# A change to a kernel

A Trainium2 kernel in raw Bass. Each change is traced through the code before it is run; then its result is given, and at the end why.

## The inputs

From the reference program:

~~~python
D_MODEL = 1024
BATCH = 1
SEQ = 512
DEPTH = 1
DEC_BATCH = 8
DEC_SEQ = 1
PAST_LEN = 256
PAGE_SIZE = 128
MIX_WIDTH = D_MODEL
SB_WIDTH = MIX_WIDTH // 2
SSM_WIDTH = MIX_WIDTH - SB_WIDTH
SB_HEAD_DIM = 64
SB_HEADS = SB_WIDTH // SB_HEAD_DIM
SB_BIAS_LO = -7.0
SB_BIAS_HI = -4.0
SSM_GROUP = 16
SSM_GROUPS = SSM_WIDTH // SSM_GROUP
SSM_STATE = 64
IN_WIDTH = 3 * SB_WIDTH + SSM_WIDTH
MEM_TOKENS = 256
MEM_HEADS = 4
MEM_HEAD_DIM = D_MODEL // MEM_HEADS
D_FF = ((8 * D_MODEL // 3 + 127) // 128) * 128
CONV_W = 3
BLOCK_Q = 128
EPS = 1e-6
DT_MIN = 1e-3
DT_MAX = 1e-1
kernel_name = "hymba_s5_stickbreaking_memxattn_convffn_step"
~~~

The reference program's inputs, by name, type and shape:

~~~text
x_prompt: float32 [1, 512, 1024]
x_sample: float32 [8, 1, 1024]
cache_sb_k: float32 [1, 20, 128, 8, 64]
cache_sb_v: float32 [1, 20, 128, 8, 64]
page_table: int32 [8, 2]
state_ssm_re: float32 [1, 8, 32, 64]
state_ssm_im: float32 [1, 8, 32, 64]
state_conv: float32 [1, 8, 2, 2816]
cache_mem_k: float32 [1, 8, 256, 4, 256]
cache_mem_v: float32 [1, 8, 256, 4, 256]
mem_prompt: float32 [1, 256, 1024]
g_mix: float32 [1, 1024]
w_in: float32 [1, 1024, 2048]
sb_bias: float32 [1, 8]
lam_re: float32 [1, 32, 64]
lam_im: float32 [1, 32, 64]
log_dt: float32 [1, 32]
b_re: float32 [1, 32, 64, 16]
b_im: float32 [1, 32, 64, 16]
c_re: float32 [1, 32, 16, 64]
c_im: float32 [1, 32, 16, 64]
d_skip: float32 [1, 512]
w_glu: float32 [1, 512, 512]
b_glu: float32 [1, 512]
g_sb_out: float32 [1, 512]
g_ssm_out: float32 [1, 512]
w_out: float32 [1, 1024, 1024]
g_mem_q: float32 [1, 1024]
g_mem_kv: float32 [1, 1024]
w_mq: float32 [1, 1024, 1024]
w_mk: float32 [1, 1024, 1024]
w_mv: float32 [1, 1024, 1024]
w_mo: float32 [1, 1024, 1024]
g_ffn: float32 [1, 1024]
w_gate: float32 [1, 1024, 2816]
w_up: float32 [1, 1024, 2816]
conv_w: float32 [1, 3, 2816]
conv_b: float32 [1, 2816]
w_down: float32 [1, 2816, 1024]
g_final: float32 [1024]
~~~

## The kernel

This version passes the check below. Parts that the changes do not touch are left out, as marked.

~~~python
from contextlib import ExitStack, contextmanager
import numpy as np
import concourse.bass as bass
from concourse import mybir
F32 = mybir.dt.float32
F32R = mybir.dt.float32r
I32 = mybir.dt.int32
ALU = mybir.AluOpType
ACT = mybir.ActivationFunctionType
AX = mybir.AxisListType
P = 128
D = 1024
KT = D // P
TP = 512
NS = 8
T = TP + NS
HALF = T // 2
EPS = 1e-6
SBW = 512
AT = SBW // P
HEADS = 8
DH = 64
PAGES = 2
PAIRS = 16
GP = 32
CH = 4
NCH = TP // CH
MT = 256
MH = 4
ROWS = NS * MH
FF = 2816
FT = FF // P
DOWN_CHUNKS = (8, 8, 6)
N_U, N_Q, N_K, N_V, N_GLU, N_MK, N_MV, N_OUT, N_MQ, N_MO, N_GU, N_DOWN, N_END = (
# ... lines 35 to 39 left out
COL = {}
# ... lines 41 to 44 left out
NCOL = _at
TWO_PI_INV = float(np.float32(1.0 / (2.0 * np.pi)))
ROUND = 12582912.0
TWO_PI_A = 6.28125
TWO_PI_B = 0.0019350051879882812
TWO_PI_C = float(2.0 * np.pi - 6.28125 - 0.0019350051879882812)
HALF_PI = float(np.pi / 2)
PI_IN = 3.1415925
class Order:
    def __init__(self, eng, sem):
        self.eng, self.sem, self.count = eng, sem, 0
    def done(self, ins):
        ins.then_inc(self.sem, 1)
        self.count = self.count + 1
        self.eng.wait_ge(self.sem, self.count)
    @contextmanager
    def loop(self, turns, per_turn):
        start = self.count
        with self.eng.Fori(0, turns) as i:
            self.count = i * per_turn + start
            yield i
        self.count = start + turns * per_turn
def build(nc, xT, memT, wblk, cols_d, bc_d, dskip_d, consts_d, pages_d, kpool, vpool, kmem, vmem,
# ... lines 68 to 71 left out
    def sem(name):
        return ctx.enter_context(nc.semaphore(name))
    def sbuf(where, name, shape, dt=F32):
        return where.enter_context(nc.sbuf_tensor(name, shape, dt))
    with ctx:
# ... lines 77 to 124 left out
        memx = mv[:, :, :].rearrange("p a (b t) -> p (a b) t", t=MT)
# ... lines 126 to 131 left out
        kpg = sbuf(att, "kpg", [P, 4, SBW])
        vpg = sbuf(att, "vpg", [P, 4, SBW])
        qbd = sbuf(att, "qbd", [P, AT, NS, 2])
        dz = sbuf(att, "dz", [P, 4, PAGES * NS * HEADS])
# ... lines 136 to 158 left out
        pj = ctx.enter_context(nc.psum_tensor("pj", [P, 4, 512], F32))
        aux = ctx.enter_context(nc.psum_tensor("aux", [P, 4, 512], F32))
# ... lines 161 to 165 left out
        mem_loaded = sem("mem_loaded")
        raw_loaded = [sem(f"raw_loaded{i}") for i in range(4)]
        kpg_loaded = [sem(f"kpg_loaded{i}") for i in range(4)]
# ... lines 169 to 215 left out
        capped = sem("capped")
# ... lines 217 to 220 left out
        a_exp = sem("a_exp")
# ... lines 222 to 224 left out
        qbd_ready = sem("qbd_ready")
        dscore_pg = sem("dscore_pg")
        dsoft_log = sem("dsoft_log")
        dz_ready = sem("dz_ready")
# ... lines 229 to 267 left out
        y_scaled = sem("y_scaled")
        def col(name, i=0, n=1):
            return cols[:, COL[name] + i:COL[name] + i + n]
        def h0(part, k):
            return col("h0_im" if part else "h0_re", NS * k, NS)
        def halves(ap):
            return ap.rearrange("p (a t) -> p a t", a=2)
        def slot(e):
            return pj[:, 2 * (e % 2):2 * (e % 2) + 2, 0:HALF]
        def raw_count(n, i=0, step=4):
            return 16 * (n // 4 + 1) + i * (16 * step // 4)
        REGION = [(0, 0, 512), (1, 128, 512), (2, 256, 512), (1, 0, 128)]
        def at(h, i, q0):
            bank, a, b = REGION[i]
            t = aux if h % 2 == 0 else pj
            return t[:, bank, a + q0 - 128 * i:b]
        def sp_at(h, i, q0):
            bank, a, b = REGION[i]
            return sp[:, h % 2, 512 * bank + a + q0 - 128 * i:512 * bank + b]
        def spans(h):
            t = aux if h % 2 == 0 else pj
            flat = t[:, :, :].rearrange("p b c -> p (b c)")
            return [(flat[:, a:b], sp[:, h % 2, a:b]) for a, b in ((0, 1024), (1280, 1536))]
        def o_bank(pair):
            return (aux if pair % 2 == 0 else pj)[:, 3, :]
        block = ctx.enter_context(nc.Block())
        @block.sync
        def _(sp_eng):
            eng = sp_eng
            def load_block(n):
                if n >= 4:
                    eng.wait_ge(lo_done, n - 3)
                eng.dma_start(w_raw[:, n % 4, :], wblk[n]).then_inc(raw_loaded[n % 4], 16)
            def load_blocks(first, last):
                with eng.Fori(0, (last - first) // 4) as i:
                    for s in range(4):
                        eng.wait_ge(lo_done, first + s - 3 + i * 4)
                        eng.dma_start(w_raw[:, (first + s) % 4, :], wblk[i * 4 + (first + s)]).then_inc(
                            raw_loaded[(first + s) % 4], 16)
# ... lines 307 to 323 left out
            eng.wait_ge(y_done, 5)
            eng.dma_start(memx, memT).then_inc(mem_loaded, 16)
            eng.wait_ge(pages_loaded, 16)
            def load_page(n, tile, pool, loaded):
                page = eng.value_load(page_ids[0:1, n:n + 1], min_val=0, max_val=pool.shape[0] - 1)
                eng.dma_start(tile[:, n % 4, :], pool[bass.ds(page, 1)].rearrange("a p n -> (a p) n")).then_inc(
                    loaded[n % 4], 16)
# ... lines 331 to 333 left out
            for n in range(4, NS * PAGES):
                eng.wait_ge(dscore_pg, n - 3)
                load_page(n, kpg, kpool, kpg_loaded)
            load_block(20)
# ... lines 338 to 347 left out
            def load_kmem(b):
                eng.dma_start(kmd[:, b % 3, :], kmem[b]).then_inc(kmd_loaded[b % 3], 16)
            def load_vmem(b):
                eng.dma_start(vmd[:, b % 2, :], vmem[b]).then_inc(vmd_loaded[b % 2], 16)
# ... lines 352 to 371 left out
        def _(pool):
            order = Order(pool, pool_order)
            def low(n, i=0):
                pool.wait_ge(hi_done, n + 1 + i * 4)
                nc.gpsimd.tensor_tensor(w_lo[:, n % 2, :], w_raw[:, n % 4, :], w_hi[:, n % 2, :].bitcast(F32),
                                        ALU.subtract).then_inc(lo_done, 1)
# ... lines 378 to 385 left out
            for i in range(CH):
# ... lines 387 to 398 left out
                low(4 + 3 * i)
                nc.gpsimd.tensor_scalar(qi, qi, -1.0, 0.0, ALU.mult, ALU.add).then_inc(q_built, 1)
                low(5 + 3 * i)
            for n in range(15, 18):
                low(n)
            def mask(h):
                diag = sp[:, h % 2, :].rearrange("p (b c) -> p b c", c=640)[:, :, 0:P]
                nc.gpsimd.affine_select(out=diag, in_=diag, compare_op=ALU.is_gt, fill=0.0, base=0,
                                        pattern=[[0, 3], [1, P]], channel_multiplier=-1)
                last = sp[:, h % 2, 512:512 + P]
                return nc.gpsimd.affine_select(out=last, in_=last, compare_op=ALU.is_gt, fill=0.0, base=0,
                                               pattern=[[1, P]], channel_multiplier=-1)
            for h in range(HEADS + 1):
# ... lines 412 to 414 left out
                if h >= 1:
                    pool.wait_ge(a_exp, h)
                    mask(h - 1).then_inc(a_masked, 1)
            with pool.Fori(0, (N_END - N_MK) // 4) as i:
# ... lines 419 to 421 left out
        def _(pe):
            def three(parts, first, last):
                for out, s_hi, s_lo, m_hi_, m_lo_ in parts:
                    pe.matmul(out, s_hi, m_hi_, start=first, stop=False)
                    pe.matmul(out, s_hi, m_lo_, start=False, stop=False)
                    ins = pe.matmul(out, s_lo, m_hi_, start=False, stop=last)
                return ins
            def wide_three(out, stationary, moving, first, last):
                pe.matmul(out, stationary[0], moving[0], start=first, stop=False, skip_group_check=True)
                pe.matmul(out, stationary[0], moving[1], start=False, stop=False, skip_group_check=True)
                return pe.matmul(out, stationary[1], moving[0], start=False, stop=last, skip_group_check=True)
            def weight(n, kt, width=P):
                return (w_hi[:, n % 2, kt * width:(kt + 1) * width], w_lo[:, n % 2, kt * width:(kt + 1) * width])
            def ready(n, e, i=0):
                pe.wait_ge(lo_done, n + 1 + i * 4)
                if e >= 2:
                    pe.wait_ge(evacuated, e - 1 + i * 4)
            def project(n, e, i=0, split_from=None):
                ready(n, e, i)
                for kt in range(KT):
                    if split_from is not None:
                        pe.wait_ge(h_split, split_from + kt + 1)
                    hi, lo = weight(n, kt)
                    ins = three([(slot(e)[:, a, :], hi, lo, halves(h_hi[:, kt, :])[:, a, :],
                                  halves(h_lo[:, kt, :])[:, a, :]) for a in range(2)], kt == 0, kt == KT - 1)
                ins.then_inc(block_done, 1)
            def feature_sums(bank, widths):
                at_ = 0
                for b, w in enumerate(widths):
                    ins = pe.matmul(aux[:, bank + b, 0:w], ones, acc[:, at_:at_ + w], start=True, stop=True)
                    at_ += w
                return ins
# ... lines 454 to 457 left out
            for i in range(4):
                pe.matmul(aux[:, 2, i:i + 1], acc[:, P * i:P * (i + 1)], ones[:, 0:1], start=True, stop=True)
            ins = pe.matmul(aux[0:NS, 2, 4:5], acc[:, TP:T], ones[:, 0:1], start=True, stop=True)
            ins.then_inc(stats_done, 1)
            for n in range(1, 4):
# ... lines 463 to 475 left out
            for k in range(PAIRS):
                out = aux[:, 0, GP * k:GP * (k + 1)]
                pe.matmul(out, wtre[:, k].rearrange("p j g -> p (j g)"), cmat[:, 0, k, :], start=True, stop=False)
                ins = pe.matmul(out, wtim[:, k].rearrange("p j g -> p (j g)"), ncim[:, k, :], start=False, stop=True)
            ins.then_inc(kernel_done, 1)
            def chunk_states(b):
# ... lines 482 to 486 left out
                if b >= 2:
                    pe.wait_ge(v_read, b - 1)
                for part, w2 in enumerate((w2re, w2im)):
                    for r in range(4):
                        k = 4 * b + r
                        ins = pe.matmul(aux[:, 2 * (b % 2) + part, P * r:P * (r + 1)], w2[:, k, :], u2[:, k, :],
                                        start=True, stop=True)
                ins.then_inc(v_done, 1)
            for n in range(N_Q, N_V):
# ... lines 496 to 498 left out
            pe.wait_ge(v_read, 3)
            for part, w2 in enumerate((w2re, w2im)):
                for k in range(PAIRS):
                    ins = pe.matmul(aux[:, 0, P * part + NS * k:P * part + NS * (k + 1)], w2[:, k, :],
                                    u_last[:, k, :], start=True, stop=True)
            ins.then_inc(vs_done, 1)
            for n in range(N_V, N_GLU):
                pair, part = divmod(n - N_V, 2)
                ready(n, N_V + pair)
                for tt in range(4):
                    bank = 2 * (pair % 2) + tt // 2
                    for j in range(4):
                        kt = 4 * part + j
                        hi, lo = weight(n, j, 2 * P)
                        h = (h_hi[:, kt, P * tt:P * (tt + 1)], h_lo[:, kt, P * tt:P * (tt + 1)])
                        wide_three(pj[:, bank, 2 * P * (tt % 2):2 * P * (tt % 2 + 1)], h, (hi, lo),
                                   kt == 0 and tt % 2 == 0, kt == KT - 1)
                for j in range(4):
                    kt = 4 * part + j
                    ins = wide_three(aux[0:NS, 1, 2 * P * pair:2 * P * (pair + 1)],
                                     (h_hi[:, kt, TP:T], h_lo[:, kt, TP:T]), weight(n, j, 2 * P),
                                     kt == 0 and pair == 0, kt == KT - 1)
                ins.then_inc(block_done, 1)
            pe.wait_ge(states_done, 4)
            pe.wait_ge(q_built, CH)
            pe.wait_ge(v_read, 4)
            pe.wait_ge(vs_read, 1)
            pe.wait_ge(vtail_read, 1)
            for a in range(4):
                for r in range(4):
                    k = 4 * a + r
                    out = aux[:, a, P * r:P * (r + 1)]
                    pe.matmul(out, qre[:, k].rearrange("p i g -> p (i g)"), sre3[:, k, 0:NCH], start=True, stop=False)
                    pe.matmul(out, qim[:, k].rearrange("p i g -> p (i g)"), sim3[:, k, 0:NCH], start=False, stop=False)
                    ins = pe.matmul(out, mt[:, k, :], u2[:, k, :], start=False, stop=True)
                ins.then_inc(y_done, 1)
            pe.wait_ge(evacuated, N_V + 2)
            for k in range(PAIRS):
                out = pj[0:GP, 0, NS * k:NS * (k + 1)]
                pe.matmul(out, qre[:, k, 0, :], h0(0, k), start=True, stop=False)
                pe.matmul(out, qim[:, k, 0, :], h0(1, k), start=False, stop=False)
                ins = pe.matmul(out, mt[:, k, 0:GP], u_first[:, k, :], start=False, stop=True)
            ins.then_inc(y_done, 1)
            def scores(h):
                pair, r0 = h // 2, DH * (h % 2)
                if h == 0:
                    pe.wait_ge(gelu_done, 1)
                    pe.wait_ge(evacuated, 16)
                if h >= 2:
                    pe.wait_ge(a_exp, h - 1)
                for i in range(4):
                    ins = pe.matmul(at(h, i, P * i), kT[r0:r0 + DH, pair, P * i:P * (i + 1)],
                                    qT[r0:r0 + DH, pair, P * i:TP], start=(i < 3), stop=(i == 3),
                                    skip_group_check=True)
                ins.then_inc(qk_done, 1)
            def cumulate(h):
                pe.wait_ge(soft_masked, h + 1)
                for i in range(4):
                    for j in range(i, 4):
                        ins = pe.matmul(at(h, i, P * j), ntri if i == j else nones, sp_at(h, j, P * j),
                                        start=False, stop=(j == 3), skip_group_check=True)
                ins.then_inc(cum_done, 1)
            def values(h):
                pair, r0 = h // 2, DH * (h % 2)
                pe.wait_ge(a_masked, h + 1)
                if h % 2 == 0 and pair >= 2:
                    pe.wait_ge(o_read, pair - 1)
                for i in range(4):
                    ins = pe.matmul(o_bank(pair)[r0:r0 + DH, P * i:TP], vtok[:, i, DH * h:DH * (h + 1)],
                                    sp_at(h, i, P * i), start=(i == 0), stop=(i == 3), skip_group_check=True)
                ins.then_inc(av_done, 1)
            scores(0)
            for h in range(HEADS + 1):
                if h >= 1:
                    values(h - 1)
                if h + 1 < HEADS:
                    scores(h + 1)
                if h < HEADS:
                    cumulate(h)
            def dcol(t, b, pair):
                at_ = (t * NS + b) * HEADS + 2 * pair
                return slice(at_, at_ + 2)
            pe.wait_ge(qbd_ready, 1)
            pe.wait_ge(a_exp, 7)
            for n in range(NS * PAGES):
                b, t = n // PAGES, n % PAGES
                pe.wait_ge(kpg_loaded[n % 4], 16 * (n // 4 + 1))
                for pair in range(AT):
                    ins = pe.matmul(aux[:, 0, dcol(t, b, pair)], kpg[:, n % 4, P * pair:P * (pair + 1)],
                                    qbd[:, pair, b, :], start=True, stop=True)
                ins.then_inc(dscore_pg, 1)
            pe.wait_ge(acc_added, 12)
            pe.matmul(aux[:, 2, 0:MT], ones, acc[:, 0:MT], start=True, stop=False)
            pe.matmul(aux[:, 2, 0:MT], ones, acc[:, MT:2 * MT], start=False, stop=True).then_inc(stats_done, 1)
            for g in range(2):
                pe.wait_ge(lo_done, N_GLU + g + 1)
                for j in range(2):
                    e = N_GLU + 2 * g + j
                    pe.wait_ge(evacuated, e - 1)
                    if e == N_GLU:
                        pe.wait_ge(y_split, AT)
                        pe.wait_ge(a_exp, HEADS)
                    if e == N_GLU + 1:
                        pe.wait_ge(o_read, 4)
                    for kt in range(AT):
                        hi, lo = (w[:, j * P:(j + 1) * P] for w in weight(N_GLU + g, kt, 2 * P))
                        ins = three([(slot(e)[:, a, :], hi, lo, halves(h_hi[:, AT + kt, :])[:, a, :],
                                      halves(h_lo[:, AT + kt, :])[:, a, :]) for a in range(2)],
                                    kt == 0, kt == AT - 1)
                ins.then_inc(block_done, 1)
            pe.wait_ge(dsp_ready, 1)
            W = NS * HEADS
            pe.matmul(aux[:, 0, P:P + W], ntri, dz[:, 1, 0:W], start=True, stop=False)
            pe.matmul(aux[:, 0, P:P + W], nones, dz[:, 1, W:2 * W], start=False, stop=True)
            pe.matmul(aux[:, 0, P + W:P + 2 * W], ntri, dz[:, 1, W:2 * W], start=True, stop=True).then_inc(
                dcum_done, 1)
            pe.wait_ge(da_ready, 1)
            for n in range(NS * PAGES):
                b, t = n // PAGES, n % PAGES
                pe.wait_ge(vpg_loaded[n % 4], 16 * (n // 4 + 1))
                for pair in range(AT):
                    ins = pe.matmul(aux[:, 1, P * t + (b * AT + pair) * 2:P * t + (b * AT + pair) * 2 + 2],
                                    vpg[:, n % 4, P * pair:P * (pair + 1)], dz[:, 3, dcol(t, b, pair)],
                                    start=True, stop=True)
                ins.then_inc(dav_pg, 1)
            pe.wait_ge(acc_added, 16)
            pe.wait_ge(root_done, 2)
            feature_sums(2, (HALF, HALF)).then_inc(stats_done, 1)
            pe.wait_ge(m_split, KT)
            with pe.Fori(0, 2) as i:
                for s in range(4):
                    n, e = N_MK + s, N_MK + 2 + s
                    ready(n, e, i)
                    for kt in range(KT):
                        hi, lo = weight(n, kt)
                        ins = three([(slot(e)[:, 0, 0:MT], hi, lo, m_hi[:, kt, :], m_lo[:, kt, :])],
                                    kt == 0, kt == KT - 1)
                    ins.then_inc(block_done, 1)
# ... lines 637 to 639 left out
            with pe.Fori(0, 2) as i:
                for s in range(4):
                    n = N_MV + s
                    pe.wait_ge(lo_done, n + 1 + i * 4)
                    if s % 2 == 0:
                        pe.wait_ge(evacuated, i * 4 + (N_MV + 2) if s == 2 else i * 3 + (N_MV + 1))
                    pair, part = divmod(s, 2)
                    for tt in range(2):
                        for j in range(4):
                            kt = 4 * part + j
                            m = (m_hi[:, kt, P * tt:P * (tt + 1)], m_lo[:, kt, P * tt:P * (tt + 1)])
                            ins = wide_three(pj[:, 2 * pair, 2 * P * tt:2 * P * (tt + 1)], m,
                                             weight(n, j, 2 * P), kt == 0 and tt == 0, kt == KT - 1)
                    ins.then_inc(block_done, 1)
            pe.wait_ge(h_split, 16)
# ... lines 655 to 660 left out
            with pe.Fori(0, 2) as i:
                for s in range(4):
                    project(N_MQ + s, N_MQ + 2 + s, i, split_from=16 if s == 0 else None)
            def mem_scores(h):
                if h == 0:
                    pe.wait_ge(evacuated, N_MO + 2)
                    pe.wait_ge(root_done, 5)
                if h >= 2:
                    pe.wait_ge(p_exp, 4 * (h - 1))
                for qt in range(4):
                    for dd in range(2):
                        ins = pe.matmul(aux[:, 2 * (h % 2) + qt // 2, MT * (qt % 2):MT * (qt % 2 + 1)],
                                        qm[:, 2 * h + dd, P * qt:P * (qt + 1)], mkT[:, 2 * h + dd, :],
                                        start=(dd == 0), stop=(dd == 1))
                ins.then_inc(s_done, 1)
            def window(f, row):
                at_ = ROWS * (row // MH) + ROWS - 1 - row
                return qz[f // 4][:, f % 4, at_:at_ + ROWS]
            def decode_values(b):
                pe.wait_ge(vmd_loaded[b % 2], 16 * (b // 2 + 1))
                for h in range(MH):
                    row = MH * b + h
                    for t in range(2):
                        flat = pz[:, t].rearrange("p c w -> p (c w)")
                        at_ = ROWS * row + ROWS - 1 - row
                        ins = pe.matmul(pj[0:ROWS, 1, 0:MT], flat[:, at_:at_ + ROWS],
                                        vmd[:, b % 2, D * t + MT * h:D * t + MT * (h + 1)],
                                        start=(row == 0 and t == 0), stop=(row == ROWS - 1 and t == 1),
                                        skip_group_check=True)
                ins.then_inc(vmd_used, 1)
# ... lines 691 to 763 left out
        def _(act):
            order = Order(act, act_order)
            def high(n, i=0, step=4):
                act.wait_ge(raw_loaded[n % 4], raw_count(n, i, step))
                if n >= 2:
                    act.wait_ge(block_done, n - 1 + i * step)
                nc.scalar.activation(w_hi[:, n % 2, :], w_raw[:, n % 4, :], ACT.Copy).then_inc(hi_done, 1)
            def square(src, width, j, i=0, per=0):
                if not (isinstance(j, int) and j == 0):
                    act.wait_ge(acc_added, j + i * per)
                nc.scalar.activation(sq[:, 0:width], src, ACT.Square).then_inc(sq_ready, 1)
            def root(group, out, src, features):
                act.wait_ge(stats_done, group + 1)
                nc.scalar.activation(out, src, ACT.Sqrt, scale=1.0 / features, bias=eps_col).then_inc(root_done, 1)
            def split_high(kt, gain):
                nc.scalar.activation(h_hi[:, kt, :], x[:, kt, :], ACT.Copy, scale=col(gain, kt)).then_inc(
                    h_hi_done, 1)
            eps_col = EPS
            sums01 = aux[:, 0:2, 0:HALF]
            sums23 = aux[:, 2:4, 0:HALF]
            act.wait_ge(cols_loaded, 16)
            nc.scalar.activation(sm[:, 8, :], col("log_dt", 0, PAIRS), ACT.Exp).then_inc(dt_done, 1)
            act.wait_ge(angle_done, 1)
            nc.scalar.activation(sm[:, 11, :], sm[:, 9, :], ACT.Exp)
            nc.scalar.activation(sm[:, 14:16, :], sm[:, 12:14, :], ACT.Sin).then_inc(polar_done, 1)
            for kt in range(KT):
                act.wait_ge(x_loaded[kt // 2], 16)
                split_high(kt, "g_mix")
                square(x[:, kt, :], T, kt)
                if kt < 2:
                    high(kt)
# ... lines 795 to 797 left out
            act.wait_ge(stats_done, 1)
            nc.scalar.activation(rinv_col[:, 0:4], aux[:, 2, 0:4], ACT.Sqrt, scale=1.0 / D, bias=eps_col)
            nc.scalar.activation(rinv_col[0:NS, 4:5], aux[0:NS, 2, 4:5], ACT.Sqrt, scale=1.0 / D, bias=eps_col)
            root(0, halves(rinv[:, :]), sums01, D)
            for n in range(3, 6):
# ... lines 803 to 810 left out
            for q in range(4):
                rows = slice(GP * q, GP * (q + 1))
                for j in range(2):
                    ins = nc.scalar.activation(
# ... lines 815 to 817 left out
                    u_first[0:GP, :, :].rearrange("p (a q) b -> p a q b", q=4)[:, :, q, :],
                    uT[rows, :, TP:T], ACT.Copy)
            ins.then_inc(u2_act, 1)
            act.wait_ge(kernel_done, 1)
            act.wait_ge(k0_added, 1)
            act.wait_ge(mt_zeroed, 1)
            mt4 = mt[:, :, :].rearrange("p k (i g) -> p k i g", i=CH)
            for lag in range(CH):
                r = GP * (CH - 1 - lag)
                src = (dskip[r:r + GP] if lag == 0 else
                       aux[r:r + GP, 0, :].rearrange("p (k g) -> p k g", k=PAIRS))
                for j in range(CH - lag):
                    ins = nc.scalar.activation(mt4[GP * j:GP * (j + 1), :, j + lag, :], src, ACT.Copy)
            ins.then_inc(mt_built, 1)
            for n in range(6, 18):
                high(n)
            act.wait_ge(y_done, 5)
            act.wait_ge(ssm_out_done, 2)
            yT4 = yT[:, :, 0:TP].rearrange("p a (c i) -> p a c i", i=CH)
            for q in range(4):
                rows = slice(GP * q, GP * (q + 1))
                for i in range(CH):
                    nc.scalar.activation(yT4[rows, :, :, i], aux[GP * i:GP * (i + 1), :, P * q:P * (q + 1)],
                                         ACT.Gelu_apprx_tanh)
                ins = nc.scalar.activation(
                    yT[rows, :, TP:T], pj[0:GP, 0, 0:PAIRS * NS].rearrange("p (a q b) -> p a q b", a=4, q=4)[:, :, q],
                    ACT.Gelu_apprx_tanh)
            ins.then_inc(gelu_done, 1)
            act.wait_ge(gelu_done, 1)
            act.wait_ge(block_done, N_GLU)
            for a in range(AT):
                nc.scalar.activation(h_hi[:, AT + a, :], yT[:, a, :], ACT.Copy).then_inc(y_hi_done, 1)
            def soft(h):
                act.wait_ge(capped, h + 1)
                for _, run in spans(h):
                    ins = nc.scalar.activation(run, run, ACT.Exp, bias=col("sb_bias", h))
                order.done(ins)
                for _, run in spans(h):
                    ins = nc.scalar.activation(run, run, ACT.Ln, bias=1.0)
                ins.then_inc(soft_log, 1)
            soft(0)
            for h in range(HEADS):
                if h + 1 < HEADS:
                    soft(h + 1)
                act.wait_ge(cum_done, h + 1)
                for src, run in spans(h):
                    ins = nc.scalar.activation(run, src, ACT.Exp, bias=col("sb_bias", h))
                ins.then_inc(a_exp, 1)
            act.wait_ge(mem_loaded, 16)
            for g in range(4):
                square(memx[:, 2 * g:2 * g + 2, :].rearrange("p a t -> p (a t)"), 2 * MT, 8 + g)
            act.wait_ge(dz_ready, 1)
            order.done(nc.scalar.activation(dz[:, 1, :], dz[:, 1, :], ACT.Exp))
            nc.scalar.activation(dz[:, 1, :], dz[:, 1, :], ACT.Ln, bias=1.0).then_inc(dsoft_log, 1)
            root(1, rinv_m[:, :], aux[:, 2, 0:MT], D)
            for m in range(AT):
                act.wait_ge(block_done, N_GLU + m // 2 + 1)
                nc.scalar.activation(slot(m), slot(m), ACT.Sigmoid, bias=col("b_glu", m)).then_inc(sig_done, 1)
                if m % 2 == 1:
                    high(N_MK + m // 2)
            for kt in range(KT):
                act.wait_ge(m_scaled, kt + 1)
                nc.scalar.activation(m_hi[:, kt, :], memx[:, kt, :], ACT.Copy).then_inc(m_hi_done, 1)
            act.wait_ge(da_arg, 1)
            nc.scalar.activation(dz[:, 3, :], dz[:, 2, :], ACT.Exp).then_inc(da_ready, 1)
            act.wait_ge(evacuated, N_GLU + AT)
            for a in range(AT):
                square(yT[:, a, :], T, 12 + a)
            root(2, halves(rinv[:, :]), sums23, SBW)
            act.wait_ge(dav_read, 1)
            for a in range(AT):
                square(osb[:, a, :], T, 16 + a)
            for n in range(N_MK + 2, N_MV + 2):
                high(n)
            act.wait_ge(mix_scaled, AT)
            root(3, halves(rinv[:, :]), sums01, SBW)
            act.wait_ge(block_done, N_MK)
            for s in range(8):
                kt = (AT + s) % KT
                act.wait_ge(mix_scaled, s + 1)
                src = yT if kt >= AT else osb
                nc.scalar.activation(h_hi[:, kt, :], src[:, kt % AT, :], ACT.Copy).then_inc(h_hi_done, 1)
                high(N_MV + 2 + s)
            def residual(base, j0):
                with act.Fori(0, 2) as i:
                    for s in range(4):
                        high(base + 2 + s, i)
                        act.wait_ge(evacuated, base + 3 + s + i * 4)
                        square(x[:, i * 4 + s, :], T, j0 + s, i, 4)
            def next_norm(group, gain, free):
                act.wait_ge(block_done, free)
                for kt in range(KT):
                    split_high(kt, gain)
                    if kt == 1:
                        root(group, halves(rinv[:, :]), sums01, D)
# ... lines 913 to 917 left out
            def mem_exp(h):
                act.wait_ge(smax_done, h + 1)
                if h >= 2:
                    act.wait_ge(pt_done, 2 * (h - 1))
                for qt in range(4):
                    nc.scalar.activation(prob[:, h % 2, qt, :],
                                         aux[:, 2 * (h % 2) + qt // 2, MT * (qt % 2):MT * (qt % 2 + 1)], ACT.Exp,
                                         bias=stat[:, h % 2, 0, qt:qt + 1],
                                         accum_out=stat[:, h % 2, 1, qt:qt + 1]).then_inc(p_exp, 1)
            mem_exp(0)
            mem_exp(1)
            act.wait_ge(drow_max, 1)
            nc.scalar.activation(drow[:, :], pj[0:ROWS, 3, 0:MT], ACT.Exp, bias=dstat[:, 0:1],
                                 accum_out=dstat[:, 1:2]).then_inc(drow_exp, 1)
            for h in range(MH):
                for kt in range(2):
                    act.wait_ge(pt_done, 2 * h + kt + 1)
                    nc.scalar.activation(probT[:, kt, :], pj[:, 0, :], ACT.Copy).then_inc(pt_copied, 1)
                    if h + kt == 0:
                        act.wait_ge(dp_turned, 1)
                        act.wait_ge(z_cleared, 1)
                        nc.scalar.activation(pz[:, :, :, ROWS - 1], pj[:, 2, 0:2 * ROWS].rearrange(
                            "p (t c) -> p t c", t=2), ACT.Copy).then_inc(dp_copied, 1)
                if h + 2 < MH:
                    mem_exp(h + 2)
                if h == MH - 1:
                    act.wait_ge(vmd_used, NS)
                    nc.scalar.activation(drow[:, :], pj[0:ROWS, 1, 0:MT], ACT.Copy).then_inc(do_rows, 1)
                act.wait_ge(o_done, h + 1)
                nc.scalar.activation(h_hi[:, 2 * h:2 * h + 2, 0:TP], pj[:, 2:4, :], ACT.Copy).then_inc(o_hi, 1)
            act.wait_ge(do_turned, 1)
            do_tiles = pj[:, 0, 0:2 * ROWS].rearrange("p (d b h) -> p h d b", d=2, h=MH)
            nc.scalar.activation(h_hi[:, :, TP:T].rearrange("p (h d) b -> p h d b", d=2), do_tiles,
                                 ACT.Copy).then_inc(do_hi, 1)
            residual(N_MO, 28)
            next_norm(5, "g_ffn", N_GU)
            with act.Fori(0, FT // 2) as i:
                for c in range(2):
# ... lines 956 to 959 left out
                    nc.scalar.activation(conv[:, c, :], gate[:, c, 2:T + 2], ACT.Identity,
                                         scale=cols[:, bass.ds(i * 2 + (COL["conv_w2"] + c), 1)],
                                         bias=cols[:, bass.ds(i * 2 + (COL["conv_b"] + c), 1)]
                                         ).then_inc(tap2_done, 1)
                    high(n + 2, i)
# ... lines 965 to 978 left out
        def _(dve):
            order = Order(dve, dve_order)
            tt, ts, stt = nc.vector.tensor_tensor, nc.vector.tensor_scalar, nc.vector.scalar_tensor_tensor
            def add_square(j, first, width=T, group=0, i=0, per=0):
                dve.wait_ge(sq_ready, j + 1 + i * per)
                if first:
                    if group:
                        dve.wait_ge(stats_done, group)
                    nc.vector.tensor_copy(acc[:, 0:width], sq[:, 0:width]).then_inc(acc_added, 1)
                else:
                    dve.wait_ge(acc_added, j + i * per)
                    tt(acc[:, 0:width], acc[:, 0:width], sq[:, 0:width], ALU.add).then_inc(acc_added, 1)
            def split_low(kt, gain, at_):
                dve.wait_ge(h_hi_done, at_)
                stt(out=h_lo[:, kt, :], in0=x[:, kt, :], scalar=col(gain, kt), in1=h_hi[:, kt, :].bitcast(F32),
                    op0=ALU.mult, op1=ALU.subtract).then_inc(h_split, 1)
            def invert(group, out=None):
                dve.wait_ge(root_done, group + 1)
                out = rinv[:, :] if out is None else out
                nc.vector.reciprocal(out, out).then_inc(rinv_done, 1)
                dve.wait_ge(rinv_done, group + 1)
            def v(i):
                return sm[:, i, :]
            def cmul(out_re, out_im, a_re, a_im, b_re, b_im, t, signal=None):
                tt(t[0], a_re, b_re, ALU.mult)
                tt(t[1], a_im, b_im, ALU.mult)
                tt(t[2], a_re, b_im, ALU.mult)
                order.done(tt(t[3], a_im, b_re, ALU.mult))
                tt(out_re, t[0], t[1], ALU.subtract)
                ins = tt(out_im, t[2], t[3], ALU.add)
                if signal is None:
                    order.done(ins)
                else:
                    ins.then_inc(signal, 1)
                    dve.wait_ge(signal, 1)
# ... lines 1014 to 1058 left out
            def wide(i):
                return v(i).unsqueeze(2).broadcast_to([P, PAIRS, GP])
# ... lines 1061 to 1085 left out
            tt(dskip[3 * GP:P], aux[3 * GP:P, 0, :].rearrange("p (k g) -> p k g", k=PAIRS), dskip[3 * GP:P],
               ALU.add).then_inc(k0_added, 1)
            dve.wait_ge(mt_built, 1)
            nc.vector.memset(ere[:, :, 0:1], 1.0)
# ... lines 1090 to 1107 left out
            def project_read(n):
                dve.wait_ge(block_done, n + 1)
                if n < N_K:
                    stt(out=halves(qT[:, n - N_Q, :]), in0=slot(n), scalar=DH ** -0.5, in1=halves(rinv[:, :]),
                        op0=ALU.mult, op1=ALU.mult).then_inc(evacuated, 1)
                else:
                    tt(halves(kT[:, n - N_K, :]), slot(n), halves(rinv[:, :]), ALU.mult).then_inc(evacuated, 1)
            def pairs_of(e, b):
                return e[:, 4 * b:4 * b + 4, :].rearrange("p k c -> p (k c)")
            def scan(b):
                dve.wait_ge(v_done, b + 1)
# ... lines 1119 to 1125 left out
                dve.wait_ge(v_read, b + 1)
                tt(t[0], t[0], t[1], ALU.add)
                order.done(tt(t[2], t[2], t[3], ALU.subtract))
                for r in range(4):
                    c = slice(NCH * r, NCH * (r + 1))
                    r4 = v(23)[:, 4 * b + r:4 * b + r + 1].broadcast_to([P, NCH])
                    nc.vector.tensor_tensor_scan(t[1][:, c], r4, t[0][:, c], 0.0, ALU.mult, ALU.add)
                    ins = nc.vector.tensor_tensor_scan(t[3][:, c], r4, t[2][:, c], 0.0, ALU.mult, ALU.add)
                order.done(ins)
            def turn_back(b):
                er, ei = pairs_of(ere, b), pairs_of(eim, b)
                t = [tmp[:, i, :] for i in range(4)]
                tw = [a.rearrange("p (k c) -> p k c", k=4) for a in t]
                out_re, out_im = (a[:, 4 * b:4 * b + 4, 1:NCH + 1] for a in (sre3, sim3))
                tt(t[0], t[1], er, ALU.mult)
                order.done(tt(t[2], t[3], ei, ALU.mult))
                order.done(tt(out_re, tw[0], tw[2], ALU.subtract))
                tt(t[0], t[1], ei, ALU.mult)
                order.done(tt(t[2], t[3], er, ALU.mult))
                tt(out_im, tw[0], tw[2], ALU.add).then_inc(states_done, 1)
                dve.wait_ge(states_done, b + 1)
            dve.wait_ge(u2_act, 1)
            for n in range(N_Q, N_V):
                project_read(n)
                if n >= N_Q + 1:
                    step = n - N_Q - 1
                    (scan if step % 2 == 0 else turn_back)(step // 2)
            turn_back(3)
            dve.wait_ge(vs_done, 1)
            lam1 = [v(i).unsqueeze(2).broadcast_to([P, PAIRS, NS]) for i in (0, 1)]
            h0s = [col(c, 0, PAIRS * NS).rearrange("p (k b) -> p k b", b=NS) for c in ("h0_re", "h0_im")]
            t = [tmp[:, i, 0:P].rearrange("p (k b) -> p k b", b=NS) for i in range(4)]
            out_re, out_im = ssm_out[:, 0, :, 0:NS], ssm_out[:, 1, :, 0:NS]
            cmul(out_re, out_im, h0s[0], h0s[1], lam1[0], lam1[1], t)
            for part, out in enumerate((out_re, out_im)):
                ins = tt(out, out, aux[:, 0, P * part:P * (part + 1)].rearrange("p (k b) -> p k b", b=NS), ALU.add)
            ins.then_inc(vs_read, 1)
            nc.vector.tensor_copy(ssm_out[:, 0, :, NS:NS + 1], sre3[:, :, NCH:NCH + 1]).then_inc(ssm_out_done, 1)
            nc.vector.tensor_copy(ssm_out[:, 1, :, NS:NS + 1], sim3[:, :, NCH:NCH + 1]).then_inc(ssm_out_done, 1)
            dve.wait_ge(vs_read, 1)
            for pair in range(2):
                dve.wait_ge(block_done, N_V + 2 * pair + 2)
                if pair == 1:
                    ts(vs, aux[0:NS, 1, :], rinv_col[0:NS, 4:5], None, ALU.mult).then_inc(vtail_read, 1)
                tt(vtok[:, :, 2 * P * pair:2 * P * (pair + 1)],
                   pj[:, 2 * pair:2 * pair + 2, :].rearrange("p b (t c) -> p (b t) c", t=2),
                   rinv_col[:, 0:4].unsqueeze(2).broadcast_to([P, 4, 2 * P]), ALU.mult).then_inc(evacuated, 2)
            dve.wait_ge(y_done, 5)
            order.done(nc.vector.memset(qbd[:, :, :, :], 0.0))
            nc.vector.tensor_copy(qbd[0:DH, :, :, 0], qT[0:DH, :, TP:T])
            nc.vector.tensor_copy(qbd[DH:P, :, :, 1], qT[DH:P, :, TP:T]).then_inc(qbd_ready, 1)
            order.done(ts(cap[:, :], col("sb_bias", 0, HEADS), -1.0, 40.0, ALU.mult, ALU.add))
            for a in range(AT):
                dve.wait_ge(y_hi_done, a + 1)
                tt(h_lo[:, AT + a, :], yT[:, a, :], h_hi[:, AT + a, :].bitcast(F32), ALU.subtract).then_inc(
                    y_split, 1)
            def read_pair(pair):
                dve.wait_ge(av_done, 2 * pair + 2)
                nc.vector.tensor_copy(osb[:, pair, 0:TP], o_bank(pair)).then_inc(o_read, 1)
            for h in range(HEADS):
                dve.wait_ge(qk_done, h + 1)
                if h >= 2:
                    dve.wait_ge(av_done, h - 1)
                for src, run in spans(h):
                    ins = ts(run, src, cap[:, h:h + 1], None, ALU.min)
                ins.then_inc(capped, 1)
                dve.wait_ge(soft_log, h + 1)
                for src, run in spans(h):
                    ins = stt(out=run, in0=src, scalar=col("sb_bias", h), in1=run, op0=ALU.add, op1=ALU.max)
                ins.then_inc(soft_done, 1)
                if h >= 3 and h % 2 == 1:
                    read_pair((h - 3) // 2)
            read_pair(3)
            for g in range(4):
                add_square(8 + g, g == 0, 2 * MT, 1)
            dve.wait_ge(dscore_pg, NS * PAGES)
            bias = col("sb_bias", 0, HEADS).unsqueeze(1).broadcast_to([P, PAGES * NS, HEADS])
            d3 = [dz[:, i, :].rearrange("p (a h) -> p a h", h=HEADS) for i in range(4)]
            order.done(tt(d3[0], aux[:, 0, 0:P].rearrange("p (a h) -> p a h", h=HEADS), bias, ALU.add))
            ts(dz[:, 1, :], dz[:, 0, :], 40.0, None, ALU.min).then_inc(dz_ready, 1)
            dve.wait_ge(dsoft_log, 1)
            tt(dz[:, 1, :], dz[:, 0, :], dz[:, 1, :], ALU.max).then_inc(dsp_ready, 1)
            invert(1, rinv_m[:, :])
            for kt in range(KT):
                stt(out=memx[:, kt, :], in0=memx[:, kt, :], scalar=col("g_mem_kv", kt), in1=rinv_m[:, :],
                    op0=ALU.mult, op1=ALU.mult).then_inc(m_scaled, 1)
            for m in range(AT):
                dve.wait_ge(sig_done, m + 1)
                tt(halves(yT[:, m, :]), slot(m), halves(yT[:, m, :]), ALU.mult).then_inc(evacuated, 1)
            dve.wait_ge(dcum_done, 1)
            tt(dz[:, 2, :], dz[:, 0, :], aux[:, 0, P:2 * P], ALU.add).then_inc(da_arg, 1)
            for kt in range(KT):
                dve.wait_ge(m_hi_done, kt + 1)
                tt(m_lo[:, kt, :], memx[:, kt, :], m_hi[:, kt, :].bitcast(F32), ALU.subtract).then_inc(m_split, 1)
            for a in range(AT):
                add_square(12 + a, a == 0, T, 2)
            dve.wait_ge(dav_pg, NS * PAGES)
            for t_ in range(PAGES):
                parts = aux[:, 1, P * t_:P * t_ + 2 * AT * NS].rearrange("p (b a e) -> p a b e", b=NS, a=AT)
                for e in range(2):
                    rows = slice(DH * e, DH * (e + 1))
                    if t_ == 0:
                        ins = nc.vector.tensor_copy(osb[rows, :, TP:T], parts[rows, :, :, e])
                    else:
                        ins = tt(osb[rows, :, TP:T], osb[rows, :, TP:T], parts[rows, :, :, e], ALU.add)
                if t_ == 0:
                    order.done(ins)
            ins.then_inc(dav_read, 1)
            invert(2)
            for a in range(AT):
                add_square(16 + a, a == 0, T, 3)
            for s in range(AT):
                stt(out=yT[:, s, :], in0=yT[:, s, :], scalar=col("g_ssm", s), in1=rinv[:, :],
                    op0=ALU.mult, op1=ALU.mult).then_inc(mix_scaled, 1)
            dve.wait_ge(kv_stored, 16 * 3)
            for n in range(N_MK, N_MV):
                dve.wait_ge(block_done, n + 1)
                nc.vector.tensor_copy(mkT[:, n - N_MK, :], slot(n)[:, 0, 0:MT]).then_inc(evacuated, 1)
            invert(3)
            for s in range(AT):
                stt(out=osb[:, s, :], in0=osb[:, s, :], scalar=col("g_sb", s), in1=rinv[:, :],
                    op0=ALU.mult, op1=ALU.mult).then_inc(mix_scaled, 1)
            for s in range(8):
                kt = (AT + s) % KT
                if s % 2 == 1:
                    pair = s // 2
                    dve.wait_ge(block_done, N_MV + s + 1)
                    nc.vector.tensor_copy(mv[:, :, 2 * P * pair:2 * P * (pair + 1)],
                                          pj[:, 2 * (pair % 2), :].rearrange("p (t c) -> p t c", t=2)
                                          ).then_inc(evacuated, 2)
                dve.wait_ge(h_hi_done, 8 + s + 1)
                src = yT if kt >= AT else osb
                tt(h_lo[:, kt, :], src[:, kt % AT, :], h_hi[:, kt, :].bitcast(F32), ALU.subtract).then_inc(h_split, 1)
            def residual(base, group, j0):
                for s in range(8):
                    dve.wait_ge(block_done, base + s + 1)
                    tt(halves(x[:, s, :]), slot(s), halves(x[:, s, :]), ALU.add).then_inc(evacuated, 1)
                    add_square(j0 + s, s == 0, T, group)
            def next_norm(group, gain, at_):
                split_low(0, gain, at_ + 1)
                split_low(1, gain, at_ + 2)
                invert(group)
                for kt in range(2, KT):
                    split_low(kt, gain, at_ + kt + 1)
            for part in range(2):
                nc.vector.memset(qz[part], 0.0)
# ... lines 1272 to 1286 left out
            def mem_max(h):
                dve.wait_ge(s_done, h + 1)
                if h >= 2:
                    dve.wait_ge(p_ready, h - 1)
                banks = aux[:, 2 * (h % 2):2 * (h % 2) + 2, :].rearrange("p b (q k) -> p (b q) k", q=2)
                nc.vector.tensor_reduce(stat[:, h % 2, 0, :], banks, AX.X, ALU.max, negate=True).then_inc(
                    smax_done, 1)
            def mem_norm(h):
                dve.wait_ge(p_exp, 4 * (h + 1))
                order.done(nc.vector.reciprocal(stat[:, h % 2, 2, :], stat[:, h % 2, 1, :]))
                tt(prob[:, h % 2], prob[:, h % 2],
                   stat[:, h % 2, 2, :].unsqueeze(2).broadcast_to([P, 4, MT]), ALU.mult).then_inc(p_ready, 1)
            mem_max(0)
            mem_max(1)
            mem_norm(0)
            mem_norm(1)
            dve.wait_ge(kmd_used, NS)
            nc.vector.tensor_reduce(dstat[:, 0:1], pj[0:ROWS, 3, 0:MT], AX.X, ALU.max, negate=True).then_inc(
                drow_max, 1)
            dve.wait_ge(drow_exp, 1)
# ... lines 1307 to 1325 left out
            with order.loop(FT // 2, 4) as i:
                for c in range(2):
                    def tap(name):
                        return cols[:, bass.ds(i * 2 + (COL[name] + c), 1)]
                    def prev(r):
                        return cols[:, bass.ds(i * (4 * NS) + (COL["conv_prev"] + 2 * NS * c + NS * r), NS)]
# ... lines 1332 to 1340 left out
                    stt(out=conv[:, c, 0:TP], in0=gate[:, c, 0:TP], scalar=tap("conv_w0"),
                        in1=conv[:, c, 0:TP], op0=ALU.mult, op1=ALU.add).then_inc(conv_done, 1)
                    dve.wait_ge(ff_gelu, c + 1 + i * 2)
                    order.done(tt(conv[:, c, :], conv[:, c, :], rinv[:, :], ALU.mult))
# ... lines 1345 to 1349 left out
            for m in range(KT):
                e = N_DOWN + 2 + m
                dve.wait_ge(block_done, N_DOWN + 3 * m + 3)
                tt(halves(x[:, m, :]), slot(e), halves(x[:, m, :]), ALU.add).then_inc(evacuated, 1)
                add_square(36 + m, m == 0, T, 6)
            invert(6)
# ... lines 1356 to 1358 left out
def kernel(**inputs):
# ... lines 1360 to 1363 left out
    def tiles(m):
        return m.T.reshape(-1, P, m.shape[0]).transpose(1, 0, 2)
    def column_block(w, c, width=P):
        b = w[:, c * width:(c + 1) * width].reshape(-1, P, width).transpose(1, 0, 2).reshape(P, -1)
        return np.pad(b, ((0, 0), (0, 1024 - b.shape[1])))
    w_in = a["w_in"][0]
    def half_blocks(w):
        return [column_block(w[D // 2 * part:D // 2 * (part + 1)], c, 2 * P)
                for c in range(w.shape[1] // (2 * P)) for part in range(2)]
# ... lines 1373 to 1382 left out
    def vector(v):
        return v.reshape(-1, P).T
    def states(m):
        m = m.reshape((PAIRS, 2, 64) + m.shape[2:])
        return np.moveaxis(m, 0, 2).reshape((P, PAIRS) + m.shape[3:])
# ... lines 1388 to 1394 left out
        sb_bias=np.broadcast_to(a["sb_bias"][0], (P, HEADS)),
# ... lines 1396 to 1427 left out
    for i, m in enumerate(data):
        arrays[f"in_{i}"] = np.ascontiguousarray(m)
        args.append(nc.dram_tensor(f"in_{i}", m.shape, mybir.dt.from_np(m.dtype), kind="ExternalInput").ap())
    for i, shape in enumerate(shapes):
        args.append(nc.dram_tensor(f"out_{i}", shape, F32, kind="ExternalOutput").ap())
# ... lines 1433 to 1435 left out
    def rows(m):
        return m.transpose(2, 1, 0).reshape(m.shape[2], -1)
# ... lines 1438 to 1449 left out
~~~

## The check

Each version is built for the chip and then run in the instruction-level simulator with its race detector on. The run must end, and the outputs must be finite and agree with the reference within bounds. A version can fail by a data race, a semaphore race, a deadlock, NaN or inf, wrong values, a read of memory that it has not written, or a refusal by the build. The simulator fills memory that was never written with NaN and refuses most reads of bytes that still belong to an earlier tile.

## Change 1, to the kernel above

~~~diff
--- before.py
+++ after.py
@@ -567,6 +567,17 @@
                     ins = pe.matmul(o_bank(pair)[r0:r0 + DH, P * i:TP], vtok[:, i, DH * h:DH * (h + 1)],
                                     sp_at(h, i, P * i), start=(i == 0), stop=(i == 3), skip_group_check=True)
                 ins.then_inc(av_done, 1)
+            def dcol(t, b, pair):
+                at_ = (t * NS + b) * HEADS + 2 * pair
+                return slice(at_, at_ + 2)
+            def decode_scores(n):
+                b, t = n // PAGES, n % PAGES
+                pe.wait_ge(kpg_loaded[n % 4], 16 * (n // 4 + 1))
+                for pair in range(AT):
+                    ins = pe.matmul(aux[:, 2, dcol(t, b, pair)], kpg[:, n % 4, P * pair:P * (pair + 1)],
+                                    qbd[:, pair, b, :], start=False, stop=True, skip_group_check=True)
+                ins.then_inc(dscore_pg, 1)
+            pe.wait_ge(qbd_ready, 1)
             scores(0)
             for h in range(HEADS + 1):
                 if h >= 1:
@@ -574,20 +585,11 @@
                 if h + 1 < HEADS:
                     scores(h + 1)
                 if h < HEADS:
+                    for n in range(PAGES * h, PAGES * (h + 1)):
+                        decode_scores(n)
                     cumulate(h)
-            def dcol(t, b, pair):
-                at_ = (t * NS + b) * HEADS + 2 * pair
-                return slice(at_, at_ + 2)
-            pe.wait_ge(qbd_ready, 1)
-            pe.wait_ge(a_exp, 7)
-            for n in range(NS * PAGES):
-                b, t = n // PAGES, n % PAGES
-                pe.wait_ge(kpg_loaded[n % 4], 16 * (n // 4 + 1))
-                for pair in range(AT):
-                    ins = pe.matmul(aux[:, 0, dcol(t, b, pair)], kpg[:, n % 4, P * pair:P * (pair + 1)],
-                                    qbd[:, pair, b, :], start=True, stop=True)
-                ins.then_inc(dscore_pg, 1)
             pe.wait_ge(acc_added, 12)
+            pe.wait_ge(dz_ready, 1)
             pe.matmul(aux[:, 2, 0:MT], ones, acc[:, 0:MT], start=True, stop=False)
             pe.matmul(aux[:, 2, 0:MT], ones, acc[:, MT:2 * MT], start=False, stop=True).then_inc(stats_done, 1)
             for g in range(2):
@@ -857,15 +859,16 @@
                 ins.then_inc(soft_log, 1)
             soft(0)
             for h in range(HEADS):
+                if 2 <= h < 6:
+                    g = h - 2
+                    act.wait_ge(mem_loaded, 16)
+                    square(memx[:, 2 * g:2 * g + 2, :].rearrange("p a t -> p (a t)"), 2 * MT, 8 + g)
                 if h + 1 < HEADS:
                     soft(h + 1)
                 act.wait_ge(cum_done, h + 1)
                 for src, run in spans(h):
                     ins = nc.scalar.activation(run, src, ACT.Exp, bias=col("sb_bias", h))
                 ins.then_inc(a_exp, 1)
-            act.wait_ge(mem_loaded, 16)
-            for g in range(4):
-                square(memx[:, 2 * g:2 * g + 2, :].rearrange("p a t -> p (a t)"), 2 * MT, 8 + g)
             act.wait_ge(dz_ready, 1)
             order.done(nc.scalar.activation(dz[:, 1, :], dz[:, 1, :], ACT.Exp))
             nc.scalar.activation(dz[:, 1, :], dz[:, 1, :], ACT.Ln, bias=1.0).then_inc(dsoft_log, 1)
@@ -1195,13 +1198,13 @@
                 ins.then_inc(soft_done, 1)
                 if h >= 3 and h % 2 == 1:
                     read_pair((h - 3) // 2)
+                if 2 <= h < 6:
+                    add_square(8 + h - 2, h == 2, 2 * MT, 1)
             read_pair(3)
-            for g in range(4):
-                add_square(8 + g, g == 0, 2 * MT, 1)
             dve.wait_ge(dscore_pg, NS * PAGES)
             bias = col("sb_bias", 0, HEADS).unsqueeze(1).broadcast_to([P, PAGES * NS, HEADS])
             d3 = [dz[:, i, :].rearrange("p (a h) -> p a h", h=HEADS) for i in range(4)]
-            order.done(tt(d3[0], aux[:, 0, 0:P].rearrange("p (a h) -> p a h", h=HEADS), bias, ALU.add))
+            order.done(tt(d3[0], aux[:, 2, 0:P].rearrange("p (a h) -> p a h", h=HEADS), bias, ALU.add))
             ts(dz[:, 1, :], dz[:, 0, :], 40.0, None, ALU.min).then_inc(dz_ready, 1)
             dve.wait_ge(dsoft_log, 1)
             tt(dz[:, 1, :], dz[:, 0, :], dz[:, 1, :], ALU.max).then_inc(dsp_ready, 1)
~~~

### Trace

1. The hunks, in order.
 - PE: `dcol` and the new `decode_scores(n)` move above `scores(0)`. The output moves from `aux[:, 0, ...]` to `aux[:, 2, ...]`, and `start=True` becomes `start=False` with `skip_group_check=True`. `qbd_ready` is waited on before `scores(0)`.
 - PE loop: pages 2h and 2h+1 run between `scores(h + 1)` and `cumulate(h)`. The old block goes, with its `pe.wait_ge(a_exp, 7)`. `pe.wait_ge(dz_ready, 1)` is added before the memory-norm sums in bank 2.
 - ACT: the four `square(memx...)` calls move into turns h=2..5, with the `mem_loaded` wait.
 - DVE: `add_square(8..11)` moves into the same turns, and the `d3[0]` add reads bank 2.

2. Columns. `dcol(t,b,pair)` starts at (8t+b)*8+2*pair. Page 0 gives 0,2,4,6; page 1 (t=1) gives 64..71; page 7 (b=3,t=1) gives 88..95; page 15 (b=7,t=1) gives 120..127. All lie in 0..127, each written once. For even heads REGION puts i=2 in bank 2 columns 256..511, and `spans` reads flat 1280..1535, the same columns. Bank 2 columns 0..255 belong to no head, so no byte overlaps.

3. Does `start=False` add onto stale sums? `scores(0)` issues `at(0, 2, ..)` with `start=(i < 3)`, true, on all 128 partitions of aux bank 2. The Trainium skill's PSUM page says such a matmul clears the written-bits of the whole 2 KiB bank on those quadrants, but not the data. Columns 0..127 are then clear, and pages 0 and 1 overwrite. `scores(2)`, `(4)` and `(6)` clear the bits again and leave earlier page data alone. Each column is written once, so every one of them overwrites. Conversely, no decode matmul has `start=True`, so head bits in 256..511 survive until `cumulate(h)`. Values are right in both directions.

4. Page loads. PE waits `kpg_loaded[n % 4]` at 16*(n//4+1): page 0 at 16, page 4 at 32, page 15 at 64. Sync reloads slot n%4 after `dscore_pg >= n-3`: page 4 needs 1, page 15 needs 12. PE increments once per page, in order, so a reload follows its reader and there is no cycle. The initial loads are in lines 331 to 333, left out, but the diff does not touch them.

5. `qbd_ready` before `scores(0)`. DVE reaches qbd after `y_done >= 5` and V evacuation, all fed by earlier PE work, so nothing there waits for `qk_done`. No cycle.

6. Squares against adds. ACT turn 2 runs square(8): it needs `acc_added >= 8`, met long before, and raises `sq_ready` to 9. DVE turn 2 ends with add_square(8), which waits 9 and gives `acc_added` 9. ACT turn 3 waits 9. DVE turn 2 needs `qk_done` 3, `av_done` 1 and `soft_log` 3; `soft(2)` ran in ACT turn 1, so that is met. ACT then does `soft(4)`, waiting `capped` 5, which needs DVE turn 3 complete: `soft_log` 4 came from ACT turn 2, `read_pair(0)` needs `av_done` 2, and `sq_ready` 10 is already given. Last, turn 5: ACT waits `acc_added` 11 from DVE turn 4 and gives `sq_ready` 12; DVE turn 5 also needs `av_done` 4 for `read_pair(1)`, which PE reaches before `cumulate(4)`. No circle. Single buffers `sq` and `acc` keep their two-way handshake, and `acc_added` 12 still precedes the PE sums.

7. Reads of bank 2 at the end. DVE waits `dscore_pg >= 16` before the `d3[0]` add. The `start=True` sum into `aux[:, 2, 0:MT]` would overwrite the scores, but `dz_ready` is raised after that DVE read, in DVE order behind `order.done`. ACT's last read of aux bank 2 is head 6's Exp, before `a_exp` 7; `values(6)` waits `a_masked` 7, behind it. That part is closed.

8. Other engines in bank 2 during the loop. The PSUM page states that a TensorE write and a VectorE read in one bank and quadrant collide even on disjoint columns. So who reads aux bank 2 while pages are scored?
 Turn 0 on PE: `scores(0)` raises `qk_done` to 1; `scores(1)` goes to pj; then `decode_scores(0)` writes aux bank 2 after only `kpg_loaded[0] >= 16`.
 DVE, turn 0: `dve.wait_ge(qk_done, h + 1)` passes at 1, then `ts(run, src, cap..., ALU.min)` over `spans(0)`, whose second span is aux bank 2 columns 256..511. After `soft_log` 1 it reads the same span again in the `stt`.
 Is there a PE wait on `capped` or `soft_done` before page 0? `scores(1)` has none, since its `a_exp` wait starts at h=2. The first ordering point is `pe.wait_ge(soft_masked, h + 1)` inside `cumulate(0)`, after the two pages. Nothing makes DVE wait for `dscore_pg` either until the end.

9. A middle and the last turn. Turn 1: `values(0)`, `scores(2)` into aux with `qk_done` 3, then pages 2 and 3 into aux bank 2. DVE turn 2 may read bank 2 for head 2 once `qk_done` is 3, `av_done` is 1 and its turn 1 has ended. The `soft_log` 2 needed for that comes from ACT, which does not need pages 2 and 3 either, so the overlap is unordered. Turn 2 repeats it: pages 4 and 5 come before `soft_masked` 3, beside head 2's cap and max. Turn 7: `cumulate(6)` and a_exp 7 precede pages 14 and 15 through `values(6)`, so that turn is clean. ACT's Exp of an even head waits `cum_done` and the next PE aux use waits on the mask chain, so ACT does not meet the pages.

10. Could the old wait have closed this? The removed `pe.wait_ge(a_exp, 7)` held every page until head 6, the last head in aux, was fully read; it went with the moved block. The new bank choice separates bytes, not banks.

11. Weighing: arithmetic, written-bits, page slots and the square handshake all hold. The remaining fault is the PE write of pages 0 and 1 in aux bank 2, unordered with DVE's two reads of head 0's span in that bank, and again for heads 2, 4 and 6. It is met in turn 0. The forecast is a PSUM bank conflict reported as a data race; the doubt is whether disjoint columns count for the detector.

Verdict before the run: it fails with a data race (chance of passing: 17 in 100).

### Result

The version failed with a data race.

~~~text
PsumBankConflict: PSUM bank conflict (core 0): DVE READ(aux) and the earlier PE WRITE(aux) both use PSUM bank 6, partitions 0-31, and nothing orders them: the earlier instruction is PE instruction #1063 and engine DVE is only synchronized with PE instructions through #1051.
Prior Instruction I-2082 :  PE Matmult out=[dt.float32@aux_set+1094:[[2048, 128], [1, 2]]] in=[dt.float32@qbd_set+48:[[64, 128], [1, 2]], dt.float32@kpg_set+896:[[2048, 128], [1, 128]]] start_tensor_calc=False stop_tensor_calc=True tile_size=(128, 128) tile_position=(0, 0)  update:S[dscore_pg]++1
Current Instruction I-5864 : DVE TensorScalarPtr out=[dt.float32@sp_set+1280:[[3840, 128], [1, 256]]] in=[dt.float32@aux_set+1280:[[2048, 128], [1, 256]], dt.float32@cap_set:[[8, 128], [1, 1]]] op0=AluOpType.min reverse0=False op1=AluOpType.bypass reverse1=False apply_transpose=False is_tensor_scalar_addr=False is_scalar_tensor_tensor=False is_tensor_tensor_scan=False negate_second_output=False  update:S[capped]++1
~~~

## Trying a fix

Step 8 found it: `aux_set+1094` is page 1, pair 3, PE #1063; #1051 ends `scores(0)`; `aux_set+1280` is head 0's cap. Pages need an interval without DVE or ACT in bank 2: odd turns, after `values(h - 1)` and before `scores(h + 1)`.

~~~diff
--- before.py
+++ after.py
@@ -583,9 +583,10 @@
                 if h >= 1:
                     values(h - 1)
+                if h % 2 == 1:
+                    for n in range(PAGES * (h - 1), PAGES * (h + 1)):
+                        decode_scores(n)
                 if h + 1 < HEADS:
                     scores(h + 1)
                 if h < HEADS:
-                    for n in range(PAGES * h, PAGES * (h + 1)):
-                        decode_scores(n)
                     cumulate(h)
             pe.wait_ge(acc_added, 12)
~~~

In odd turns `values(h - 1)` has waited for `a_masked`, behind the even head's last Exp, and the next cap in aux needs `qk_done` from the later `scores(h + 1)`. Turns 1, 3, 5 and 7 take four pages each, 16 in all; reloads need only earlier pages, so no cycle appears. The written-bits stay clear for each first write. A fault in the moved squares or in left-out lines could still show, but the handshakes count correctly. Chance of passing: 88 in 100.

The patched version passed the check.

The run confirms that four pages in turns 1, 3, 5 and 7 pass; the patched version was not run on a chip. It cures the fault without a new wait: the pages follow the `a_exp` chain and precede the `qk_done` increment of the next even head. Given up is page work in even turns, and `scores(h + 1)` now stands behind four page-load waits. Even turns, inside `cumulate(h)` after its `soft_masked` wait, look likely too; lines 412 to 414 are left out.

## Why change 1 failed

The rule is in the message and in the Trainium skill's PSUM page: TensorE and VectorE must not be in one bank and quadrant together, even on disjoint columns. In the passing kernel all pages came after the loop, whose `values(6)` waits for `a_masked` 7 and so for `a_exp` 7; that place alone put them behind head 6, and `pe.wait_ge(a_exp, 7)` asked for the same again. A chip would be harmed if the two overlapped: the page reports PSUM_COLLISION with mostly wrong data for the reader.

The trace in hindsight. The forecast was right. Step 8 decided it: it named turn 0, the pages in aux bank 2 and DVE's cap read, which waits only for `qk_done`.

The doubt in step 11, whether disjoint columns count for the detector, is settled: they do. The further overlaps for heads 2, 4 and 6 follow from the code, but the failing run stopped before them. Step 9 is false in one part: in turn 2 pages 4 and 5 are not beside head 2's cap. They follow `values(1)`, which waits through `a_masked` 2 for `a_exp` 2, and ACT raises that after `soft(2)` has waited for `capped` 3. Only head 2's max is unordered with them; its cap is unordered with pages 2 and 3 of turn 1. The patched version closes them too: its pages come after the last Exp of one even head and before the scores of the next. Step 8 takes the `soft_masked` wait as an ordering point, and the lines that raise it are left out; the reported pair does not need it.

To carry over. When PE matmuls are moved into a loop in which VectorE or ScalarE reads or writes PSUM, compare banks and quadrants as well as columns. For each shared bank and quadrant, check that the other engine's access waits, directly or through a chain, for the moved matmuls, or that they wait for its access.
